# A change to a kernel

A Trainium2 kernel in Tile. Each change is traced through the code before it is run; then its result is given, and at the end why.

## The inputs

From the reference program:

~~~python
D_MODEL = 1024
BATCH = 1
SEQ = 1024
DEPTH = 1
EPS = 1e-6
POOL_WINDOWS = (2, 4, 8, 16)
N_POOL_GROUPS = len(POOL_WINDOWS)
POOL_WIDTH = D_MODEL // 2
POOL_GC = POOL_WIDTH // N_POOL_GROUPS
HEAD_DIM = 64
N_Q_HEADS = (D_MODEL // 2) // HEAD_DIM
N_KV_HEADS = 2
GROUP = N_Q_HEADS // N_KV_HEADS
ATTN_WIDTH = N_Q_HEADS * HEAD_DIM
KV_WIDTH = N_KV_HEADS * HEAD_DIM
WINDOW = 128
BLOCK = 128
NEG_INF = -1e30
ROPE_THETA = 500000.0
ROT_DIM = HEAD_DIM // 4
N_BRANCHES = 2
GATE_WIDTH = N_BRANCHES * D_MODEL
IN_SPLITS = (POOL_WIDTH, POOL_WIDTH + ATTN_WIDTH, POOL_WIDTH + ATTN_WIDTH + KV_WIDTH,
             POOL_WIDTH + ATTN_WIDTH + 2 * KV_WIDTH)
IN_WIDTH = POOL_WIDTH + ATTN_WIDTH + 2 * KV_WIDTH + GATE_WIDTH
D_FF = 4 * D_MODEL
kernel_name = "hybrid_pool_swa_sink_gated_block"
_drawn_inputs = setup_inputs
def setup_inputs(seed: int = 0) -> dict:
    key = jax.random.key(seed)
    ks = jax.random.split(key, 16)
    nrm = jax.random.normal
    f32 = jnp.float32
    def gain(k):
        return 1.0 + 0.1 * nrm(k, (DEPTH, D_MODEL), f32)
    return {
        "x": nrm(ks[0], (BATCH, SEQ, D_MODEL), f32),
        "g_mix_pre": gain(ks[1]),
        "w_in": nrm(ks[2], (DEPTH, D_MODEL, IN_WIDTH), f32) * D_MODEL ** -0.5,
        "b_in": 0.02 * nrm(ks[3], (DEPTH, IN_WIDTH), f32),
        "w_pool": nrm(ks[4], (DEPTH, N_POOL_GROUPS, POOL_GC, POOL_GC), f32) * POOL_GC ** -0.5,
        "pool_scale": 1.0 + 0.1 * nrm(ks[5], (DEPTH, POOL_WIDTH), f32),
        "attn_sinks": 0.5 * nrm(ks[6], (DEPTH, N_Q_HEADS), f32),
        "w_branch_pool": nrm(ks[7], (DEPTH, POOL_WIDTH, D_MODEL), f32) * POOL_WIDTH ** -0.5,
        "w_branch_attn": nrm(ks[8], (DEPTH, ATTN_WIDTH, D_MODEL), f32) * ATTN_WIDTH ** -0.5,
        "w_out": nrm(ks[9], (DEPTH, D_MODEL, D_MODEL), f32) * D_MODEL ** -0.5,
        "g_mix_post": gain(ks[10]),
        "g_mlp_pre": gain(ks[11]),
        "w_up": nrm(ks[12], (DEPTH, D_MODEL, D_FF), f32) * D_MODEL ** -0.5,
        "w_down": nrm(ks[13], (DEPTH, D_FF, D_MODEL), f32) * D_FF ** -0.5,
        "g_mlp_post": gain(ks[14]),
    }
def setup_inputs(seed=0):
    import zlib
    import numpy as np
    out = dict(_drawn_inputs(seed))
    spreads = {}
    factors = {'b_in': 3.3, 'attn_sinks': 8.0}
    for name, (base, spread) in spreads.items():
        noise = np.random.default_rng([zlib.crc32(name.encode()), seed]).standard_normal(out[name].shape)
        drawn = base * np.exp(spread * noise) if base else spread * noise
        out[name] = __import__('jax').numpy.asarray(drawn.astype(out[name].dtype))
    for name, factor in factors.items():
        out[name] = (out[name] * factor).astype(out[name].dtype)
    return out
~~~

## The kernel

This version passes the check below. Parts that the changes do not touch are left out, as marked.

~~~python
import numpy as np
from contextlib import ExitStack
import concourse.bass as bass
import concourse.tile as tile
from concourse import mybir
from concourse._compat import with_exitstack
F32 = mybir.dt.float32
F32R = mybir.dt.float32r
AF = mybir.ActivationFunctionType
ALU = mybir.AluOpType
AX = mybir.AxisListType
P = 128
S = 1024
D = 1024
NT = S // P
NK = D // P
EPS = 1e-6
NEG = -1e30
WINDOWS = (2, 4, 8, 16)
NH = 8
HD = 64
ROT = 16
THETA = 500000.0
F = 4096
NF = F // P
HEAD_ORDER = (0, 4, 1, 5, 2, 6, 3, 7)
PASSES = ((0, 0), (0, 1), (1, 0))
C_ID = 0
C_MASK = C_ID + P
C_COS = C_MASK + 2 * P
C_SIN = C_COS + NT * 8
C_CNT = C_SIN + NT * 8
C_N = C_CNT + 16
V_G = 0
V_BU = V_G + 8
V_BG = V_BU + 4
V_PS = V_BG + 16
V_GM = V_PS + 4
V_N = V_GM + 8
@with_exitstack
def block_kernel(ctx: ExitStack, tc, xt, x, consts, vecs, sinks, b_qkv, g_post, g_mlp_post,
                 w_qkv, w_u, w_g, w_pool, w_bp, w_ba, w_o, w_up, w_dn, x1_dram, spill, y_dram, wbp_dram, f_dram, r_dram, out):
    nc = tc.nc
    act, dve, pool, pe = nc.scalar, nc.vector, nc.gpsimd, nc.tensor
    cp = ctx.enter_context(tc.tile_pool(name="cp", bufs=1))
    bcp = ctx.enter_context(tc.tile_pool(name="bcp", bufs=2))
    st = ctx.enter_context(tc.tile_pool(name="st", bufs=3))
    wp = ctx.enter_context(tc.tile_pool(name="wp", bufs=6))
    sp = ctx.enter_context(tc.tile_pool(name="sp", bufs=3))
    psa_pool = tc.tile_pool(name="psa", bufs=1, space=bass.MemoryType.PSUM)
    psum = {"pool": psa_pool.__enter__(), "bufs": {"sc": 1, "at": 3, "mm": 3}}
    z_dram, u_dram = (spill[i:j] for i, j in ((0, 16), (16, 20)))
    sum_dram = [[spill[i] for i in rows] for rows in ((20,), (21,), (22, 28), (23, 29, 30, 31))]
    t_dram = {n: spill[24 + i].rearrange("p (k n) -> p k n", n=512)
              for i, n in enumerate(("T1", "T3", "T2", "T4"))}
    cnt = [0]
    def nm(s):
        cnt[0] += 1
        return f"{s}_{cnt[0]}"
    def stage(shape):
        return st.tile([P] + shape, F32, tag="st", name=nm("st"))
    def wslot(shape):
        return wp.tile([P] + shape, F32R, tag="wh", name=nm("wh"))
    yp_pool = tc.tile_pool(name="yy", bufs=4, side="right")
    yy = yp_pool.__enter__()
    ga_ = ctx.enter_context(tc.tile_pool(name="ga", bufs=6))
    ap_pool = tc.tile_pool(name="ap", bufs=1)
    ap_ = ap_pool.__enter__()
    def at(tag, bufs, shape, dt=F32):
        return ap_.tile([P] + shape, dt, tag=tag, name=nm(tag), bufs=bufs)
    def bank(tag, shape=None):
        return psum["pool"].tile([P] + (shape or [512]), F32, tag=tag, name=nm(tag), bufs=psum["bufs"][tag])
    def small(n=8, tag="sm"):
        return sp.tile([P, n], F32, tag=tag, name=nm(tag))
    def flat(t):
        return t.rearrange("p a b -> p (a b)")
    def f32(ap):
        return ap.bitcast(F32)
    def split(hi, lo, src, eng=dve, first=None):
        if first is None:
            act.copy(hi, src)
        else:
            first.tensor_copy(hi, src)
        eng.tensor_tensor(lo, src, f32(hi), ALU.subtract)
    def rsqrt(out_r, sums, n):
        s = small()
        act.activation(s[:, :n], sums, AF.Sqrt, scale=1.0 / D, bias=eps)
        ms = small()
        dve.tensor_scalar(ms[:, :n], sums, 1.0 / D, EPS, ALU.mult, ALU.add)
# ... lines 90 to 99 left out
    ROOT_D = D ** -0.5
# ... lines 101 to 119 left out
    cst = cp.tile([P, C_N], F32, name="cst")
    vec = cp.tile([P, V_N], F32, name="vec")
    ssq = cp.tile([P, NT], F32, name="ssq")
    ms1 = cp.tile([P, NT], F32, name="ms1")
    eps_y = cp.tile([P, NT], F32, name="eps_y")
    cp.tile([P, 40], F32, name="room")
    snk = cp.tile([P, NH], F32, name="snk")
    nsnk = cp.tile([P, NH], F32, name="nsnk")
    r1 = cp.tile([P, NT], F32, name="r1")
    eps = cp.tile([P, 1], F32, name="eps")
    dve.memset(eps, EPS)
    pad = sp.tile([P, 32], F32, name="pad", bufs=1)
# ... lines 132 to 134 left out
    warm = small(1, "warm")
    act.activation(warm, eps, AF.Identity)
    ident = cst[:, C_ID:C_ID + P]
    from_prev = cst[:, C_MASK:C_MASK + P].bitcast(mybir.dt.uint32)
    own_t = cst[:, C_MASK + P:C_MASK + 2 * P]
    neg = pad[:, :1]
    def bcast(src, n):
        t = bcp.tile([P, 1024], F32, tag="bc", name=nm("bc"))
        nc.sync.dma_start(t[:, :n], src.unsqueeze(0).broadcast_to([P, n]))
        return t
    xpool = tc.tile_pool(name="xp", bufs=16, side="right", reuse_waits="tile")
# ... lines 146 to 148 left out
    zeros = xp.tile([P, 2, 512], F32R, tag="x", name="zeros")
    dve.memset(f32(zeros[:, 0, :]), 0.0)
    def mm_q(n, k, bq):
        for j, (xh, h) in enumerate(PASSES):
            pe.matmul(bq, xs_[k][n // 4][:, xh, n % 4 * P:(n % 4 + 1) * P], wq[k][:, h, :],
                      start=k == 0 and j == 0, stop=k == NK - 1 and j == 2)
    def bkv_of(n):
        return bkv[n // 2 * 2][:, n % 2, :] if n < 4 else bkv[n][:, 0, :]
    def mm_kv(n, k, joint=False):
        for j, (xh, h) in enumerate(PASSES):
            pe.matmul(bkv_of(n), xs_[k][n // 4][:, xh, n % 4 * P:(n % 4 + 1) * P],
                      wkv[k // 2][:, h, k % 2, :], start=k == 0 and j == 0 and not (joint and n % 2),
                      stop=k == NK - 1 and j == 2 and not (joint and n % 2 == 0))
# ... lines 162 to 167 left out
    def token_square(n):
        t = at("s8", 3, [D])
        nc.sync.dma_start(t, x[n])
        act.activation(t, t, AF.Square, accum_out=ssq[:, n:n + 1])
    def cast_x(t, xs, gk, c, o):
        d = slice(c.start - o, c.stop - o)
        act.activation(t[:, 0, d], xs[:, c], AF.Identity, scale=gk)
        dve.scalar_tensor_tensor(t[:, 1, d], xs[:, c], gk, f32(t[:, 0, d]), ALU.mult, ALU.subtract)
    QUARTER, FIRST, SECOND = slice(0, 128), slice(0, 512), slice(512, 1024)
    REST = slice(128, 512)
    owed_x = []
    for k in range(NK):
# ... lines 180 to 192 left out
        if k < 2:
            owed_x.append((k, xs))
        elif k == 2:
            for k_, x_ in owed_x:
                nc.sync.dma_start(x_[:, SECOND], xt[k_][:, SECOND])
        halves_ = [xp.tile([P, 2, 512], F32R, tag="x", name=nm("x")) for _ in range(2)]
        gk = vec[:, V_G + k:V_G + k + 1]
        q = wslot([2, 512]) if k < 6 else ga_.tile([P, 2, 512], F32R, tag="ga", name=nm("wq"))
        if k % 2 == 0:
            wkv.append(ga_.tile([P, 2, 2, 256], F32R, tag="ga", name=nm("wkv")))
        kv = wkv[-1]
        xs_.append(halves_)
        if k == 0:
            split(q[:, 0, :], q[:, 1, :], ws[:, :512])
# ... lines 207 to 218 left out
        if k >= 2:
            token_square(k - 2)
        wq.append(q)
        for n in range(4):
            mm_q(n, k, bq[n])
# ... lines 224 to 236 left out
    def pre_qkv(n):
        tf = yy.tile([P, 1024], F32, tag="y", name=nm("y")) if n in (2, 3) else at("qkv", 3, [1024])
# ... lines 239 to 247 left out
        b = sp.tile([P, 10, 2, 8], F32, tag="rb", name=nm("rb"), bufs=1)
# ... lines 249 to 254 left out
    def split_v(src, tag, bufs):
        t = at(tag, bufs, [2, 2, HD], F32R)
        split(t[:, :, 0, :], t[:, :, 1, :], src, pool, pool)
        return t.rearrange("p a l d -> p a (l d)")
# ... lines 259 to 283 left out
    SCALE = HD ** -0.5
    def wide(ap):
        return ap.unsqueeze(1).unsqueeze(1).broadcast_to([P, 2, 2, P])
# ... lines 287 to 304 left out
    def score_prev(n, g):
        s4, other = prev.pop((n, g))
        dve.copy_predicated(s4, wide(from_prev), other)
    def softmax_max(n):
        s8 = scores[n].rearrange("p a b k -> p (a b) k")
        nmx, es, den = (sp.tile([P, NH], F32, tag=t, name=nm(t)) for t in ("nmx", "es", "den"))
        dve.tensor_reduce(nmx, s8, AX.X, ALU.max)
        dve.scalar_tensor_tensor(nmx, nmx, -SCALE, nsnk, ALU.mult, ALU.min)
        dve.tensor_tensor(es, snk, nmx, ALU.add)
        soft[n] = s8, nmx, es, den
    def softmax_exp(n, heads):
        s8, nmx, es, den = soft[n]
        if heads[0] == 0:
            act.activation(es, es, AF.Exp)
        for h in heads:
            act.activation(s8[:, h], s8[:, h], AF.Exp, scale=SCALE, bias=nmx[:, h:h + 1], accum_out=den[:, h:h + 1])
    def softmax_scale(n):
        s8, nmx, es, den = soft.pop(n)
        dve.tensor_tensor(den, den, es, ALU.add)
        dve.reciprocal(den, den)
        dve.tensor_tensor(s8, s8, den.unsqueeze(2).broadcast_to([P, NH, P]), ALU.mult)
    probs = {}
    def attend_t(n):
        s8 = scores.pop(n)
        pt = [at("s4", 4, [NH, P], F32R) for _ in range(2)]
        for kv in range(2):
            b = bank("at", [4, P])
            for m in range(4):
                pe.transpose(b[:, m], s8[:, kv, m], ident)
            split(*(t[:, 4 * kv:4 * kv + 4] for t in pt), b)
        probs[n] = pt, None
    def attend_own(n):
        if n:
            pt = probs[n][0]
            pc = [at("s4", 4, [NH, P], F32R) for _ in range(2)]
            for t, s in zip(pc, pt):
                dve.tensor_tensor(t, f32(s), own_t.unsqueeze(1).broadcast_to([P, NH, P]), ALU.mult)
            probs[n] = pt, pc
    def attend_v(n):
        pt, pc = probs.pop(n)
        yt = yy.tile([P, 2, 4, P], F32, tag="y", name=nm("yt"))
# ... lines 346 to 357 left out
    rb = bcp.tile([P, 1024], F32, tag="bc", name="rb_all")
    def make_rb():
        nc.sync.dma_start(r_dram.rearrange("n p -> p n"), r1)
        nc.sync.dma_start(rb, r_dram.rearrange("n p -> (n p)").unsqueeze(0).broadcast_to([P, S]))
    def load_w(src, shape):
        ws = stage(shape)
        nc.sync.dma_start(ws, src)
        hi, lo = wslot(shape), wslot(shape)
        split(hi, lo, ws)
        return hi, lo
    def mm_fm(bs, whi, wlo, rhs, nk):
        for k in range(nk):
            for th in range(2):
                for hl in range(2):
                    pe.matmul(bs[th], whi[:, k, :], rhs(k, hl, th), start=k == 0 and hl == 0, stop=False)
            for th in range(2):
                pe.matmul(bs[th], wlo[:, k, :], rhs(k, 0, th), start=False, stop=k == nk - 1)
    def xr(k, hl, th):
        return xs_[k][th][:, hl, :]
    OPERAND = {1: "B11", 2: "B21", 3: "B22", 4: "T4", 5: "T1", 6: "T2", 7: "T3"}
    class Pairs:
        def __init__(self, src, big, result, close_first, close0, close1):
            self.src, self.big, self.result = src, big, result
            self.close_first, self.close0, self.close1 = close_first, close0, close1
            self.X = {n: [None] * 4 for n in OPERAND.values()}
            self.raw, self.w, self.sums, self.f0, self.b1 = {}, {}, {}, {}, {}
        def sum_tile(self, p):
            return ga_.tile([P, 2, 4, P], F32, tag="ga", name=nm("ws"))
        def load(self, f, t=None):
            t = stage([NK, P]) if t is None else t
            nc.sync.dma_start(t, self.src[f])
            self.raw[f] = t
        def operand(self, p, i):
            r0, r1_ = self.raw[2 * p], self.raw.get(2 * p + 1)
            if i in (5, 6, 3):
                if p not in self.sums:
                    self.sums[p] = self.sum_tile(p)
                    dve.tensor_tensor(self.sums[p][:, 0], r1_[:, :4], r1_[:, 4:], ALU.add)
                src, s2 = self.sums[p][:, 0], self.sums[p][:, 1]
                if i == 6:
                    dve.tensor_tensor(s2, src, r0[:, :4], ALU.subtract)
                    src = s2
                elif i == 3:
                    src = r0[:, 4:]
                    dve.tensor_tensor(src, src, s2, ALU.subtract)
            elif i == 7:
                src = r0[:, :4]
                dve.tensor_tensor(src, r0[:, :4], r1_[:, :4], ALU.subtract)
            else:
                src = r0[:, :4] if i == 1 else r0[:, 4:] if i == 2 else r1_[:, 4:]
            t = self.big([2, 4, P]) if i in (5, 6, 7) and p else wslot([2, 4, P])
            split(t[:, 0], t[:, 1], src)
            self.w[p, i] = t
        def prepare(self, p):
            self.load(2 * p)
            self.operand(p, 1)
            self.operand(p, 2)
        def mm(self, b, p, i, kts=range(4), after=False):
            w, xo = self.w[p, i], self.X[OPERAND[i]]
            for kt in kts:
                for j, (wh, xh) in enumerate(PASSES):
                    pe.matmul(b, w[:, wh, kt, :], xo[kt][:, xh, :], start=not after and kt == 0 and j == 0,
                              stop=kt == 3 and j == 2, skip_group_check=after)
        def m1(self, p, b, f=None):
            self.b1[p] = b
            self.mm(b, p, 1)
            self.f0[p] = self.result() if f is None else f
            act.copy(self.f0[p][:, 512:], b)
        def m2(self, p):
            b = self.b1.pop(p)
            self.mm(b, p, 2, after=True)
            self.close_first(self.f0[p][:, :512], b)
        def rest(self, p, f1, b6, b7, b5, done=(), side=lambda: None, b4=None):
            f0 = self.f0.pop(p)
            u2 = f0[:, 512:]
# ... lines 433 to 461 left out
    def flush(todo):
        while todo:
            todo.pop(0)()
    def ar(shape):
        return ga_.tile([P] + shape, F32R, tag="ga", name=nm("ar"))
    def load_u(gi):
        ws = stage([NK, P])
        nc.sync.dma_start(ws, w_u[gi])
        def parts():
            wu[gi] = wslot([NK, P]), wslot([NK, P])
            split(*wu[gi], ws)
        between[1].append(parts)
    def load_wb(gi):
        ws = stage([D])
        nc.sync.dma_start(ws, w_bp[gi])
        def parts():
            hi, lo = wb[gi] = wslot([D]), wslot([D])
            sc = vec[:, V_PS + gi:V_PS + gi + 1]
            act.activation(hi, ws, AF.Identity, scale=sc)
            dve.scalar_tensor_tensor(lo, ws, sc, f32(hi), ALU.mult, ALU.subtract)
        between[0].append(parts)
    def shifted(gi, i):
        src = sum_dram[gi][i - 1] if i else u_dram[gi]
        pool.dma_start(sum_dram[gi][i][:, 1 << i:], src[:, :S - (1 << i)], accum_op=ALU.add)
    def u_half(gi, th):
        if th == 0:
            ut[gi] = ga_.tile([P, S], F32, tag="ga", name=nm("u"))
# ... lines 489 to 505 left out
    def wb_half(gi, dj):
        if dj == 0:
            wt[gi] = ga_.tile([P, D], F32, tag="ga", name=nm("wt"))
# ... lines 509 to 514 left out
        def out():
            act.copy(t[:, sl], b)
            if dj == 1:
                nc.sync.dma_start(wbp_dram[:, :, gi, :].rearrange("m c n -> c m n"),
                                  t.rearrange("c (m n) -> c m n", n=P))
        between[dj].append(out)
    ut, wt, wpts, held = {}, {}, [], [False]
    def others():
        for n in range(4, NT):
# ... lines 524 to 536 left out
            if n == 4:
                late.append(lambda: pre_qkv(4))
            else:
                pre_qkv(n)
        wps = stage([4, P])
        nc.sync.dma_start(wps, w_pool)
        between[0].append(lambda: split(wpt[:, 0], wpt[:, 1], wps))
        wpt = bcp.tile([P, 2, 4, P], F32R, tag="bc", name="wpt")
        wpts.append(wpt)
        for gi in (3, 2, 1, 0):
            load_wb(gi)
            if gi:
                load_u(gi - 1)
            yield from u_half(gi, 0)
            for g, i in {2: ((3, 0),), 1: ((3, 1), (2, 0)), 0: ((3, 2), (2, 1), (1, 0))}.get(gi, ()):
                shifted(g, i)
            if gi < 3:
                yield from wb_half(gi + 1, 1)
            yield from u_half(gi, 1)
            for g, i in {2: ((3, 1),), 1: ((3, 2), (2, 1)), 0: ((3, 3),)}.get(gi, ()):
                nc.sync.dma_start(sum_dram[g][i], sum_dram[g][i - 1], max_dma_last_dim=4096)
            yield from wb_half(gi, 0)
        yield from wb_half(0, 1)
    def release():
        held[0] = False
        while len(held) > 1:
            flush(between[held.pop()])
    stream = others()
    owed = [0.0]
    def fill(t):
        owed[0] += t
        while owed[0] > 0:
            c = next(stream, None)
            if c is None:
                owed[0] = 0.0
                return
            owed[0] -= c
    def pool_in(gi, u, t):
        w, bias, step = WINDOWS[gi], vec[:, V_BU + gi:V_BU + gi + 1], 1 << len(sum_dram[gi])
        act.activation(u, u, AF.Identity, bias=bias)
        while step < w:
            n = y_place()
            dve.tensor_tensor(n[:, step:], t[:, step:], t[:, :S - step], ALU.add)
            dve.tensor_copy(n[:, :step], t[:, :step])
            t, step = n, 2 * step
        edge = t[:, :w - 1]
        dve.scalar_tensor_tensor(edge, edge, float(w), cst[:, C_CNT:C_CNT + w - 1], ALU.mult, ALU.mult)
        act.activation(t, t, AF.Identity, bias=bias, scale=1.0 / w)
        dve.tensor_tensor(u, t, u, ALU.subtract)
    def y_place():
        return flat(yy.tile([P, 2, 512], F32, tag="y", name=nm("t")))
    def gate_first(f, b):
        dve.tensor_tensor(f, b, rb[:, :512], ALU.mult)
    def gate_close(m, f):
        act.activation(f, f, AF.Sigmoid, bias=vec[:, V_BG + m:V_BG + m + 1])
        nc.scalar.dma_start(z_dram[m], f)
    def gate_close0(m, f):
        dve.tensor_tensor(f[:, 512:], f[:, 512:], rb[:, 512:], ALU.mult)
        gate_close(m, f)
    def gate_close1(m, f):
        dve.tensor_tensor(f, f, rb, ALU.mult)
        gate_close(m, f)
    def gate_result():
        return flat(yy.tile([P, 2, 512], F32, tag="y", name=nm("z")))
    gt = Pairs(w_g, ar, gate_result, gate_first, gate_close0, gate_close1)
    raw_x = {}
    def load_x(kt, place):
        for k in (kt, 4 + kt):
            t = place()
            nc.sync.dma_start(t, xt[k])
            raw_x.setdefault(kt, []).append(t)
    def build_gate(kt, place):
        ab = raw_x.pop(kt)
        act.activation(ab[0], ab[0], AF.Identity, scale=vec[:, V_G + kt:V_G + kt + 1])
        gb = vec[:, V_G + 4 + kt:V_G + 5 + kt]
        a0, a1, b0, b1 = (t[:, th * 512:(th + 1) * 512] for t in ab for th in range(2))
# ... lines 613 to 616 left out
        yield
        for name, src in (("T2", b1), ("T1", a0), ("T3", a1), ("T4", b0)):
            t = place()
            split(t[:, 0, :], t[:, 1, :], src)
            gt.X[name][kt] = t
        yield
    for kt in range(4):
        for n, (k, th) in (("B11", (kt, 0)), ("B21", (4 + kt, 0)), ("B22", (4 + kt, 1))):
            gt.X[n][kt] = xs_[k][th]
    LOW, HIGH = range(4), range(4, 8)
    with tc.manual_schedule(engines={mybir.EngineType.PE, mybir.EngineType.DVE, mybir.EngineType.Activation}):
# ... lines 628 to 658 left out
        for n in range(NT):
# ... lines 660 to 683 left out
            if n == 6:
                load_x(0, lambda: at("qkv", 3, [S]))
            elif n == 7:
                gt.prepare(0)
# ... lines 688 to 696 left out
        load_x(1, lambda: ga_.tile([P, S], F32, tag="ga", name=nm("xr")))
        for _ in build_gate(0, lambda: xp.tile([P, 2, 512], F32R, tag="x", name=nm("T"))):
# ... lines 699 to 701 left out
    psum["pool"] = ctx.enter_context(tc.tile_pool(name="ps", bufs=4, space=bass.MemoryType.PSUM,
                                                reuse_waits="tile"))
    psum["bufs"] = {"at": 4, "mm": 4}
    gp_pool = tc.tile_pool(name="gp", bufs=17, reuse_waits="tile")
    gp = gp_pool.__enter__()
    def g32(shape):
        return gp.tile([P] + shape, F32, tag="g", name=nm("g"))
    def gr(shape):
        return gp.tile([P] + shape, F32R, tag="g", name=nm("gr"))
    def negate(names, kh, th):
        t = bcp.tile([P, 2, 512], F32, tag="bc", name=nm("neg"))
        nc.sync.dma_start(t, y_dram[th][:, 2 * kh:2 * kh + 2])
        act.activation(t, t, AF.Identity, scale=-1.0)
        for name in names:
            pool.dma_start(t_dram[name], t)
    def add(name, src):
        pool.dma_start(t_dram[name], src, accum_op=ALU.add, max_dma_last_dim=4096)
    def quad_sums(part):
        if part == 0:
            negate(("T1", "T3"), 0, 1)
            add("T3", y_dram[1][:, 2:4])
            add("T1", y_dram[0][:, 0:2])
        else:
            negate(("T4",), 1, 0)
            pool.dma_start(t_dram["T2"], t_dram["T3"], max_dma_last_dim=4096)
            add("T2", y_dram[0][:, 0:2])
            add("T4", t_dram["T2"])
    NG0, NHELD = 8, 6
    def first(p):
        gt.m1(p, bank("mm"), g32([S]) if 2 <= p < NHELD else None)
    def second(p):
        gt.m2(p)
        if p >= NHELD:
            nc.scalar.dma_start(z_dram[2 * p], gt.f0.pop(p))
    def later_builds():
        for kt in (1, 2, 3):
            yield from build_gate(kt, lambda: gr([2, 512]))
    with tc.manual_schedule(engines={mybir.EngineType.PE, mybir.EngineType.DVE, mybir.EngineType.Activation,
                                     mybir.EngineType.SP}):
        builds = later_builds()
        gt.load(6)
        gt.load(8)
        load_x(2, lambda: g32([S]))
        first(0)
        first(1)
        for p in range(NG0):
# ... lines 748 to 760 left out
            if p == 1:
                load_x(3, lambda: ga_.tile([P, S], F32, tag="ga", name=nm("xr")))
            if p + 5 < NG0:
                gt.load(2 * p + 10)
            elif p < 5:
                gt.load(p - 3)
            elif p == 6:
                gt.load(2)
                gt.load(3, g32([NK, P]))
    shifted(3, 3)
    shifted(0, 0)
    def x32(shape):
        return xp.tile([P] + shape, F32, tag="x", name=nm("q"))
    def x_place(shape):
        return xp.tile([P] + shape, F32R, tag="x", name=nm("wo"))
    def b32(shape):
        return bcp.tile([P] + shape, F32, tag="bc", name=nm("ws"))
    class Halves:
        PRODUCT = {1: ("A11", "B11"), 2: ("A12", "B21"), 3: ("S4", "B22"), 4: ("A22", "T4"),
                   5: ("S1", "T1"), 6: ("S2", "T2"), 7: ("S3", "T3")}
        def __init__(self, w, quad, base):
            self.w, self.quad, self.base = w, quad, base
            self.raw, self.ops, self.wraw, self.wops, self.tmp, self.x = {}, {}, {}, {}, {}, {}
        def load(self, name):
            q = {"B11": (0, 0), "B21": (1, 0), "B22": (1, 1)}.get(name)
            self.raw[name] = x32([2, 512])
            nc.sync.dma_start(self.raw[name], self.quad(*q) if q else t_dram[name])
        def split(self, name, place):
            raw, (hi, lo) = self.raw.pop(name), (place([2, 512]), place([2, 512]))
            self.ops[name] = hi, lo
            if name in ("T1", "T4"):
                act.activation(hi, raw, AF.Identity, scale=-1.0)
                dve.scalar_tensor_tensor(lo, raw, -1.0, f32(hi), ALU.mult, ALU.subtract)
            else:
                split(hi, lo, raw)
        def load_w(self, p):
            r = stage([2, 4, P])
            nc.sync.dma_start(r, self.w[2 * p:2 * p + 2].rearrange("m p k n -> p m k n"))
            self.wraw[p] = r
        def weights(self, p):
            r = self.wraw.pop(p)
            a11, a12, a21, a22 = (r[:, m, 2 * k:2 * k + 2] for m in range(2) for k in range(2))
            t = b32([4, 2, P])
            dve.tensor_tensor(t[:, 0], a21, a22, ALU.add)
            dve.tensor_tensor(a21, a11, a21, ALU.subtract)
            dve.tensor_tensor(t[:, 1], t[:, 0], a11, ALU.subtract)
            dve.tensor_tensor(t[:, 2], a12, t[:, 1], ALU.subtract)
            rh, rl = wslot([4, 2, P]), wslot([4, 2, P])
            sh, sl = ar([3, 2, P]), ar([3, 2, P])
            def splits():
                split(rh, rl, r.rearrange("p m (h k) n -> p (m h) k n", h=2))
                split(sh, sl, t[:, :3])
            self.wops[p] = {n: (h[:, i], l[:, i]) for n, h, l, i in (
                ("A11", rh, rl, 0), ("A12", rh, rl, 1), ("S3", rh, rl, 2), ("A22", rh, rl, 3),
                ("S1", sh, sl, 0), ("S2", sh, sl, 1), ("S4", sh, sl, 2))}
            return splits
        def mm(self, b, p, i, after=False):
            wn, xn = self.PRODUCT[i]
            w, xo = self.wops[p][wn], self.ops[xn]
            for kt in range(2):
                for j, (wh, xh) in enumerate(PASSES):
                    pe.matmul(b, w[wh][:, kt, :], xo[xh][:, kt, :], start=not after and kt == 0 and j == 0,
                              stop=kt == 1 and j == 2, skip_group_check=after)
        def bank(self, p):
            return bank("at" if p % 2 == 0 else "mm")
        def first(self, p):
            z = zg[self.base, p]
            x, t = self.bank(p), g32([2, 512])
            self.x[p], self.tmp[p] = x, t
            self.mm(x, p, 1)
            act.copy(t[:, 0], x)
            b = self.bank(p)
            self.mm(b, p, 2)
            dve.tensor_tensor(t[:, 1], t[:, 0], b, ALU.add)
            dve.tensor_tensor(z[0][:, 0], z[0][:, 0], t[:, 1], ALU.mult)
        def rest(self, p, sides, between):
            z, x, t, t2 = zg[self.base, p], self.x.pop(p), self.tmp.pop(p), g32([2, 512])
            y = self.bank(p)
            self.mm(y, p, 5)
# ... lines 840 to 854 left out
            dve.tensor_tensor(z[0][:, 1], z[0][:, 1], x, ALU.mult)
    ba = Halves(w_ba, lambda kh, th: y_dram[th][:, 2 * kh:2 * kh + 2], 8)
    zg, ysp, dif = {}, {}, {}
    def gate_pair(base, j):
        zg[base, j] = [g32([2, 512]) for _ in range(2)]
        for th, t in enumerate(zg[base, j]):
            nc.sync.dma_start(t, z_dram[base + 2 * j:base + 2 * j + 2, :, th * 512:(th + 1) * 512]
                              .rearrange("m p n -> p m n"))
    def branch(w, rhs, base, m):
        if m % 2 == 0:
            gate_pair(base, m // 2)
        z = zg[base, m // 2]
        whi, wlo = load_w(w, [4, P])
        bs = [bank("mm"), bank("mm")]
        mm_fm(bs, whi, wlo, rhs, 4)
        for th in range(2):
            dve.tensor_tensor(z[th][:, m % 2], z[th][:, m % 2], bs[th], ALU.mult)
    def pool_load(gi):
        dif[gi] = [yy.tile([P, S], F32, tag="y", name=nm("d")) for _ in range(2)]
        for t, src in zip(dif[gi], (u_dram[gi], sum_dram[gi][-1])):
            nc.sync.dma_start(t, src)
    def pool_split(gi):
        hi = xp.tile([P, S], F32R, tag="x", name=nm("yphi"))
        lo = xp.tile([P, S], F32R, tag="x", name=nm("yplo"))
        u, t = dif.pop(gi)
        pool_in(gi, u, t)
        split(hi, lo, u)
        ysp[gi] = hi, lo
    W_Q = {(a, b): w_o[4 * b:4 * b + 4, :, 512 * a:512 * a + 512] for a in range(2) for b in range(2)}
    def wo_load(quad, place, behind=None):
        ts = [place([2, 512]) for _ in range(2)]
        for t in ts if behind else ():
            pool.tensor_copy(t[:, 0, :1], behind[:, 0, :1])
        for j, t in enumerate(ts):
            nc.sync.dma_start(t, W_Q[quad][2 * j:2 * j + 2].rearrange("k p n -> p k n"))
        return ts
    def wo_add(ts, quad):
        for j, t in enumerate(ts):
            pool.dma_start(t, W_Q[quad][2 * j:2 * j + 2].rearrange("k p n -> p k n"), accum_op=ALU.add)
    def a32(shape):
        return ga_.tile([P] + shape, F32, tag="ga", name=nm("s1"))
    def bc32(shape):
        return bcp.tile([P] + shape, F32, tag="bc", name=nm("s3"))
    def xq32():
        return flat(x32([2, 512]))
    def nothing():
        pass
    PAIR = (6, 7, 5, 4, 3)
    with tc.manual_schedule(engines={mybir.EngineType.SP, mybir.EngineType.Pool}):
        extra = {(0, 2): lambda: quad_sums(0), (1, 0): lambda: quad_sums(1),
                 (4, 2): lambda: w_todo.append(ba.weights(0)),
                 (5, 1): lambda: ba.load("B11"), (5, 3): lambda: ba.load("B21"),
                 (5, 4): lambda: (ba.load("B22"), ba.split("B11", x_place)),
                 (6, 0): lambda: (ba.load("T1"), ba.split("B21", x_place)),
                 (6, 2): lambda: (ba.load("T2"), ba.split("B22", gr)),
                 (6, 4): lambda: w_todo.pop()(),
                 (7, 0): lambda: ba.split("T1", x_place),
                 (7, 1): lambda: w_todo.append(ba.weights(1)),
                 (7, 2): lambda: (ba.load("T3"), ba.split("T2", gr)),
                 (7, 3): lambda: (ba.load("T4"), ba.split("T3", gr))}
        w_todo = []
        for i in (5, 4, 3):
            gt.operand(0, i)
        for p in range(8):
            if NHELD <= p + 1 < 8:
                gt.f0[p + 1] = gate_result()
                nc.sync.dma_start(gt.f0[p + 1], z_dram[2 * p + 2])
            if p + 2 < 8:
                gt.load(2 * p + 4)
                gt.load(2 * p + 5, None if p in (0, 2) else g32([NK, P]))
            if p == 4:
                ba.load_w(0)
            elif p == 6:
                ba.load_w(1)
            elif p == 7:
                gate_pair(8, 0)
            order, steps = iter(PAIR), iter(range(9))
            def side():
                k = next(steps)
                if p < 7:
                    i = next(order, None)
                    if i:
                        gt.operand(p + 1, i)
                extra.get((p, k), nothing)()
            tag = "at" if p % 2 == 0 else "mm"
            gt.rest(p, gate_result(), bank(tag), bank(tag), bank(tag), side=side, b4=None if p else bank("mm"))
        ba.load_w(2)
        ba.first(0)
        gate_pair(8, 1)
        w_todo.pop()()
        ba.first(1)
        ba.split("T4", x_place)
        def w_next(p):
            if p + 2 < 4:
                w_todo.append(ba.weights(p + 2))
        def w_split(p):
            if w_todo:
                w_todo.pop()()
        for p in range(4):
            if p < 1:
                ba.load_w(p + 3)
            if p < 2:
                gate_pair(8, p + 2)
# ... lines 958 to 960 left out
            elif p == 3:
                wo_add(sums, (1, 1))
            ba.rest(p, (nothing if p < 0 else lambda: w_next(p), nothing, lambda: w_split(p),
                        lambda: pool_split(p) if p < 3 else None),
                    (lambda: ba.first(p + 2)) if p < 2 else nothing)
    gop, wop = {}, {}
    def split_pairs(srcs, place, behind=None):
        ops = [(place([2, 512]), place([2, 512])) for _ in srcs]
        for hi, _ in ops if behind else ():
            pool.tensor_copy(hi[:, 0, :1], behind[:, 0, :1])
        for (hi, lo), t in zip(ops, srcs):
            split(hi, lo, t)
        return ops
    def merge(j):
        for z, zp in zip(zg[8, j], zg.pop((0, j))):
            dve.tensor_tensor(z, z, zp, ALU.add)
    def merged(kh, th):
        return [zg[8, 2 * kh + j][th] for j in range(2)]
    def pooled(m, ks):
        if m not in pw:
# ... lines 981 to 999 left out
    for m in range(8):
# ... lines 1001 to 1006 left out
        for th in range(2):
# ... lines 1008 to 1013 left out
        if m == 0:
            wop[1] = split_pairs(wo_load((0, 0), stage), x_place)
        elif m == 2:
            wop[5] = split_pairs(sums, x_place, zg[0, 1][1])
            wo_add(sums, (0, 0))
        elif m in (4, 6):
            j = m // 2 - 2
            gop.setdefault(1, []).extend(split_pairs(b11[j:j + 1], gr))
            dve.tensor_tensor(b11[j], b11[j], b12[j], ALU.subtract)
    gop[5] = split_pairs(b11, ar)
    xpool.__exit__(None, None, None)
    xqpool = tc.tile_pool(name="xq", bufs=4, side="right", reuse_waits="tile")
    xq = xqpool.__enter__()
    opool = tc.tile_pool(name="wo", bufs=12, side="right", reuse_waits="tile")
    wo = opool.__enter__()
    def o_place(shape):
        return wo.tile([P] + shape, F32R, tag="wo", name=nm("wo"))
    def xq_tile(shape, dt=F32R, name="x1"):
        return xq.tile([P] + shape, dt, tag="x1", name=nm(name))
    def yy_tile(shape, dt=F32R, name="x1"):
        return yy.tile([P] + shape, dt, tag="y", name=nm(name))
    def mean_sq(src_halves, junk_halves):
        a = small(2, "sq")
        for i in range(2):
            act.activation(junk_halves[i], src_halves[i], AF.Square, scale=ROOT_D, accum_out=a[:, i:i + 1])
        b = small()[:, :1]
        dve.tensor_scalar(b, a[:, 0:1], EPS, None, ALU.add)
        r = small(1, "rr")
        rsqrt_sum(r, a[:, 1:2], b)
        return r
    def halves(t):
        return t[:, :512], t[:, 512:]
    hs = [None] * NT
    def wo_mm(i, bs, after=False, blocks=()):
        for t in range(4):
            for kt in range(4):
                for j, (gh, wh) in enumerate(PASSES):
                    pe.matmul(bs[t], gop[i][kt // 2][gh][:, kt % 2, t * P:(t + 1) * P], wop[i][kt // 2][wh][:, kt % 2],
                              start=not after and kt == 0 and j == 0, stop=kt == 3 and j == 2, skip_group_check=after)
                if (t, kt) in blocks:
                    build_first(*blocks[t, kt])
            yield t
    def out_post(n, second):
        t = hs[n]
        src = t[:, :512], second
        xs = stage([D])
        nc.sync.dma_start(xs, x[n])
        r = mean_sq(src, (junk_o, junk_o))
        for dj in range(2):
            sl = slice(dj * 512, (dj + 1) * 512)
            dve.scalar_tensor_tensor(t[:, sl], src[dj], r, gpost_b[:, sl], ALU.mult, ALU.mult)
        dve.tensor_tensor(xs, xs, t, ALU.add)
        nc.sync.dma_start(x1_dram[n], xs)
        act.activation(t, xs, AF.Identity, scale=r1[:, n:n + 1])
    def square_x1(n):
        t = stage([D])
        nc.sync.dma_start(t, x1_dram[n])
        act.activation(t, t, AF.Square, scale=ROOT_D, accum_out=ms1[:, n:n + 1])
    def close_eps():
        dve.tensor_scalar(ms1, ms1, EPS, None, ALU.add)
        dve.tensor_tensor(eps_y, r1, r1, ALU.mult)
        dve.tensor_tensor(eps_y, eps_y, ms1, ALU.mult)
        dve.tensor_tensor(eps_y, eps_y, eps_y, ALU.mult)
        dve.tensor_scalar(eps_y, eps_y, EPS, None, ALU.mult)
    def gain(k):
        return vec[:, V_GM + k:V_GM + k + 1]
    def split_gain(t, src, k):
        act.activation(t[:, 0, :], src, AF.Identity, scale=gain(k))
        dve.scalar_tensor_tensor(t[:, 1, :], src, gain(k), f32(t[:, 0, :]), ALU.mult, ALU.subtract)
    raw = [None] * 4
    def tr_block(th, k, tag="at"):
        b = bank(tag, [4, P])
        for i in range(4):
            pe.transpose(b[:, i, :], hs[4 * th + i][:, k * P:(k + 1) * P], ident)
        return flat(b)
    def build_first(kt, h):
        if h == 0:
            raw[kt] = ga_.tile([P, 2, 512], F32, tag="ga", name=nm("raw"))
        k = 4 * h + kt
        b = tr_block(0, k, "at" if h else "mm")
        t = gr([2, 512])
        split_gain(t, b, k)
        act.activation(raw[kt][:, h, :], b, AF.Identity, scale=gain(k))
        X["B21" if h else "B11"][kt] = t
    def build_second(kt):
        b12, b22 = tr_block(1, kt), tr_block(1, 4 + kt)
# ... lines 1100 to 1102 left out
        act.activation(t3, b12, AF.Identity, scale=gain(kt))
# ... lines 1104 to 1111 left out
    def second_parts(kt, parts):
        for name, src in parts:
            t = (xq_tile([2, 512], name=name) if kt == 0 else
                 fp.tile([P, 2, 512], F32R, tag="T", name=nm(name)))
            split(t[:, 0, :], t[:, 1, :], src)
            X[name][kt] = t
    def build_third(kt):
        second_parts(kt, (("T1", raw[kt][:, 0, :]), ("T4", raw[kt][:, 1, :])))
    def up_close_first(f, b):
        act.activation(f, b, AF.Relu)
    f_odd = {}
    def up_close0(m, f):
        act.activation(f[:, 512:], f[:, 512:], AF.Relu)
        act.activation(f, f, AF.Square)
        def store():
            g = f_odd.pop(m + 1)
            t = g32([2, 512])
            s4 = bcp.tile([P, 1024], F32, tag="bc", name=nm("s4"))[:, :512]
# ... lines 1130 to 1140 left out
    def flush():
        while stores:
            stores.pop()()
    def up_close1(m, f):
        act.activation(f, f, AF.Relu)
        act.activation(f, f, AF.Square)
        f_odd[m] = f
        nc.scalar.dma_start(f_dram[m // 2][:, 2:4, :], f.rearrange("p (a b) -> p a b", b=512))
    def up_big(shape):
        return yy_tile(shape, name="wx")
    class UpPairs(Pairs):
        def sum_tile(self, p):
            return bcp.tile([P, 2, 4, P], F32, tag="bc", name="ws_first") if p == 0 else super().sum_tile(p)
    up = UpPairs(w_up, up_big, lambda: g32([S]), up_close_first, up_close0, up_close1)
    X = up.X
# ... lines 1156 to 1176 left out
    junk_o = bcp.tile([P, 1024], F32, tag="bc", name="junk_o")[:, :512]
# ... lines 1178 to 1205 left out
    fpool = tc.tile_pool(name="fp", bufs=12, side="right", reuse_waits="tile")
    fp = fpool.__enter__()
    NP = NF // 2
    NF0 = 7
    A_OF = {1: 0, 7: 1, 2: 2, 4: 3, 5: 4, 6: 5, 3: 6}
    B_OF = {"B11": (0, 0), "B12": (0, 1), "B21": (1, 0), "B22": (1, 1)}
    NS = NF // 4
# ... lines 1213 to 1215 left out
    def f_block(c, s_):
        return f_rows[s_, c]
    def w_block(name, s_):
        h, dj = B_OF[name]
        return w_rows[s_, h][:, :, dj * 512:(dj + 1) * 512]
    for p in range(3, NF0):
        up.load(2 * p, fp.tile([P, NK, P], F32, tag="T", name=nm("wr")))
# ... lines 1223 to 1227 left out
    def first_kt(kt):
        up.mm(b6, 0, 6, (kt,))
        up.mm(b7, 0, 7, (kt,))
# ... lines 1231 to 1265 left out
    def load_pair(p):
        up.load(2 * p)
        up.load(2 * p + 1, g32([NK, P]))
    load_pair(1)
    up.rest(0, bcp.tile([P, S], F32, tag="bc", name="f1_first"), b6, b7, bank("at"), done=(6, 7),
# ... lines 1271 to 1303 left out
    rpool = tc.tile_pool(name="rp", bufs=24, side="right", reuse_waits="tile")
    rp = rpool.__enter__()
    dl = ctx.enter_context(tc.tile_pool(name="dl", bufs=16, reuse_waits="tile"))
    def acc4(name):
        return [dl.tile([P, 512], F32, tag="acc", name=nm(name), bufs=16) for _ in range(4)]
    def raw_tile():
        return dl.tile([P, 2, 512], F32, tag="raw", name=nm("raw"), bufs=4)
    sq = sp.tile([P, 2, NT], F32, tag="fsq", name="fsq", bufs=1)
    rr = sp.tile([P, NT], F32, tag="frr", name="frr", bufs=1)
    junk = dl.tile([P, 512], F32, tag="junk", name="junk", bufs=1)
    res, xf = {}, {}
    def resident(name, s_):
        t = rp.tile([P, 2, 512], F32, tag="w", name=nm(name))
        nc.sync.dma_start(t, w_block(name, s_))
        res[name, s_] = t
    def streamed(name, s_):
        t = raw_tile()
        nc.sync.dma_start(t, w_block(name, s_))
        return t
# ... lines 1323 to 1336 left out
                dve.tensor_tensor(wt, res["B12", s_], wt, ALU.subtract)
# ... lines 1338 to 1344 left out
                dve.tensor_tensor(wt, res["B22", s_], wt, ALU.subtract)
            elif i == 7:
                wt = res["B12", s_]
                dve.tensor_tensor(wt, res["B22", s_], wt, ALU.subtract)
            else:
                wt = streamed("B21", s_)
                dve.tensor_tensor(wt, wt, res["B11", s_], ALU.subtract)
# ... lines 1352 to 1356 left out
    def down_mm(i, s_, bs, after, order):
        for s2, k2, t in order:
            fo, wo_ = opers[i, s2]
            for j, (fh, wh) in enumerate(PASSES):
                pe.matmul(bs[t], fo[fh][:, k2, t * P:(t + 1) * P], wo_[wh][:, k2, :],
                          start=not after and s2 == 0 and k2 == 0 and j == 0,
                          stop=s2 == NS - 1 and k2 == 1 and j == 2, skip_group_check=after)
    def fin_sq(n, dj, v):
        act.activation(junk, v, AF.Square, scale=ROOT_D, accum_out=sq[:, dj, n:n + 1])
    def fin_gain(dj, o, v):
        dve.tensor_tensor(o, v, gfin_b[:, dj * 512:(dj + 1) * 512], ALU.mult)
    def fin_half(n, dj, v):
        fin_sq(n, dj, v)
        fin_gain(dj, v, v)
    def load_x1(n):
        t = rp.tile([P, 2, 512], F32, tag="w", name=nm("xf"))
        nc.sync.dma_start(flat(t), x1_dram[n])
        xf[n] = t
    def add_eps(ns, dj):
        dve.tensor_tensor(sq[:, dj, ns], sq[:, dj, ns], eps_y[:, ns], ALU.add)
    def fin_out(n, hv):
        for dj in (1, 0):
            o = xf[n][:, dj, :]
            dve.scalar_tensor_tensor(o, hv[dj][n % 4], rr[:, n:n + 1], o, ALU.mult, ALU.add)
            (nc.scalar if dj and n == NT - 1 else nc.sync).dma_start(out[n][:, dj * 512:(dj + 1) * 512], o)
    PRODUCTS = (1, 5, 6, 3, 7, 2, 4)
    LATE = 3
# ... lines 1384 to 1386 left out
    AHEAD = 2
# ... lines 1388 to 1444 left out
    def fm(w, nm_):
        kk = w.shape[0] // P
        return c(w.reshape(kk, P, nm_, P).transpose(2, 1, 0, 3))
# ... lines 1448 to 1483 left out
def kernel(**inputs):
# ... lines 1485 to 1488 left out
    for name, arr in _layout(inputs):
        arrays[f"in_{name}_dram"] = np.ascontiguousarray(arr)
        args.append(nc.dram_tensor(f"in_{name}_dram", arr.shape, F32, kind="ExternalInput").ap())
    x1 = nc.dram_tensor("x1_dram", (NT, P, D), F32, kind="Internal").ap()
    spill = nc.dram_tensor("spill_dram", (32, P, S), F32, kind="Internal").ap()
    yd = nc.dram_tensor("y_dram", (2, P, 4, 512), F32, kind="Internal").ap()
    wbp = nc.dram_tensor("wbp_dram", (8, P, 4, P), F32, kind="Internal").ap()
    fd = nc.dram_tensor("f_dram", (NF // 2, P, 7, 512), F32, kind="Internal").ap()
    rd = nc.dram_tensor("r_dram", (NT, P), F32, kind="Internal").ap()
    out = nc.dram_tensor("out_0_dram", (NT, P, D), F32, kind="ExternalOutput").ap()
# ... lines 1499 to 1503 left out
~~~

## The check

Each version is built for the chip and then run in the instruction-level simulator with its race detector on. The run must end, and the outputs must be finite and agree with the reference within bounds. A version can fail by a data race, a semaphore race, a deadlock, NaN or inf, wrong values, a read of memory that it has not written, or a refusal by the build. The simulator fills memory that was never written with NaN and refuses most reads of bytes that still belong to an earlier tile. Tile gives a tile its slot at its first write; tiles of one tag take their slots in the order in which the code first writes them, while other ready work may be reordered; a deadlock over slots is found when the kernel is built.

## Change 1, to the kernel above

~~~diff
--- before.py
+++ after.py
@@ -51,8 +51,6 @@
     psum = {"pool": psa_pool.__enter__(), "bufs": {"sc": 1, "at": 3, "mm": 3}}
     z_dram, u_dram = (spill[i:j] for i, j in ((0, 16), (16, 20)))
     sum_dram = [[spill[i] for i in rows] for rows in ((20,), (21,), (22, 28), (23, 29, 30, 31))]
-    t_dram = {n: spill[24 + i].rearrange("p (k n) -> p k n", n=512)
-              for i, n in enumerate(("T1", "T3", "T2", "T4"))}
     cnt = [0]
     def nm(s):
         cnt[0] += 1
@@ -708,24 +706,6 @@
         return gp.tile([P] + shape, F32, tag="g", name=nm("g"))
     def gr(shape):
         return gp.tile([P] + shape, F32R, tag="g", name=nm("gr"))
-    def negate(names, kh, th):
-        t = bcp.tile([P, 2, 512], F32, tag="bc", name=nm("neg"))
-        nc.sync.dma_start(t, y_dram[th][:, 2 * kh:2 * kh + 2])
-        act.activation(t, t, AF.Identity, scale=-1.0)
-        for name in names:
-            pool.dma_start(t_dram[name], t)
-    def add(name, src):
-        pool.dma_start(t_dram[name], src, accum_op=ALU.add, max_dma_last_dim=4096)
-    def quad_sums(part):
-        if part == 0:
-            negate(("T1", "T3"), 0, 1)
-            add("T3", y_dram[1][:, 2:4])
-            add("T1", y_dram[0][:, 0:2])
-        else:
-            negate(("T4",), 1, 0)
-            pool.dma_start(t_dram["T2"], t_dram["T3"], max_dma_last_dim=4096)
-            add("T2", y_dram[0][:, 0:2])
-            add("T4", t_dram["T2"])
     NG0, NHELD = 8, 6
     def first(p):
         gt.m1(p, bank("mm"), g32([S]) if 2 <= p < NHELD else None)
@@ -782,17 +762,18 @@
             self.w, self.quad, self.base = w, quad, base
             self.raw, self.ops, self.wraw, self.wops, self.tmp, self.x = {}, {}, {}, {}, {}, {}
         def load(self, name):
-            q = {"B11": (0, 0), "B21": (1, 0), "B22": (1, 1)}.get(name)
+            q = {"B11": (0, 0), "B12": (0, 1), "B21": (1, 0), "B22": (1, 1)}[name]
             self.raw[name] = x32([2, 512])
-            nc.sync.dma_start(self.raw[name], self.quad(*q) if q else t_dram[name])
+            nc.sync.dma_start(self.raw[name], self.quad(*q))
+        def combine(self, name, x, y, op, place):
+            t = self.raw[place]
+            dve.tensor_tensor(t, self.raw[x], self.raw[y], op)
+            del self.raw[place]
+            self.raw[name] = t
         def split(self, name, place):
-            raw, (hi, lo) = self.raw.pop(name), (place([2, 512]), place([2, 512]))
+            raw, (hi, lo) = self.raw[name], (place([2, 512]), place([2, 512]))
             self.ops[name] = hi, lo
-            if name in ("T1", "T4"):
-                act.activation(hi, raw, AF.Identity, scale=-1.0)
-                dve.scalar_tensor_tensor(lo, raw, -1.0, f32(hi), ALU.mult, ALU.subtract)
-            else:
-                split(hi, lo, raw)
+            split(hi, lo, raw)
         def load_w(self, p):
             r = stage([2, 4, P])
             nc.sync.dma_start(r, self.w[2 * p:2 * p + 2].rearrange("m p k n -> p m k n"))
@@ -901,17 +882,18 @@
         pass
     PAIR = (6, 7, 5, 4, 3)
     with tc.manual_schedule(engines={mybir.EngineType.SP, mybir.EngineType.Pool}):
-        extra = {(0, 2): lambda: quad_sums(0), (1, 0): lambda: quad_sums(1),
-                 (4, 2): lambda: w_todo.append(ba.weights(0)),
-                 (5, 1): lambda: ba.load("B11"), (5, 3): lambda: ba.load("B21"),
-                 (5, 4): lambda: (ba.load("B22"), ba.split("B11", x_place)),
-                 (6, 0): lambda: (ba.load("T1"), ba.split("B21", x_place)),
-                 (6, 2): lambda: (ba.load("T2"), ba.split("B22", gr)),
-                 (6, 4): lambda: w_todo.pop()(),
-                 (7, 0): lambda: ba.split("T1", x_place),
-                 (7, 1): lambda: w_todo.append(ba.weights(1)),
-                 (7, 2): lambda: (ba.load("T3"), ba.split("T2", gr)),
-                 (7, 3): lambda: (ba.load("T4"), ba.split("T3", gr))}
+        extra = {(4, 2): lambda: w_todo.append(ba.weights(0)),
+                 (5, 1): lambda: ba.load("B11"), (5, 2): lambda: ba.load("B12"), (5, 3): lambda: ba.load("B22"),
+                 (5, 4): lambda: (ba.load("B21"), ba.split("B11", x_place)),
+                 (6, 0): lambda: ba.combine("T1", "B12", "B11", ALU.subtract, "B11"),
+                 (6, 1): lambda: ba.split("B22", gr),
+                 (6, 2): lambda: ba.combine("T3", "B22", "B12", ALU.subtract, "B12"),
+                 (6, 3): lambda: ba.combine("T2", "B22", "T1", ALU.subtract, "B22"),
+                 (6, 4): lambda: (w_todo.pop()(), ba.split("B21", x_place)),
+                 (7, 0): lambda: ba.combine("T4", "B21", "T2", ALU.subtract, "B21"),
+                 (7, 1): lambda: (w_todo.append(ba.weights(1)), ba.split("T1", gr)),
+                 (7, 2): lambda: ba.split("T2", gr),
+                 (7, 3): lambda: ba.split("T3", gr)}
         w_todo = []
         for i in (5, 4, 3):
             gt.operand(0, i)
~~~

### Trace

1. The diff in order.
 - `t_dram` goes: names for spill rows 24 to 27.
 - `negate`, `add` and `quad_sums` go: one `bc` tile per `negate`, Pool DMAs, accumulates into DRAM.
 - `Halves.load` accepts only B11, B12, B21, B22, in tag `x` (16 slots).
 - `combine` is new: a DVE subtract between raw tiles in SBUF, result in place, renamed.
 - `split` no longer pops, and no longer negates T1 and T4.
 - The `extra` table is rewritten. T1's pair moves from `x_place` (tag `x`) to `gr` (tag `g`, `bufs=17`).

2. Is the algebra kept? Before, T1 in DRAM was -B12 + B11, negated at split: B12 - B11. T3 was -B12 + B22. T2 was T3 + B11 = B22 - B12 + B11. T4 was -B21 + T2, negated: B21 - T2. Now T1 = B12 - B11, T3 = B22 - B12, T2 = B22 - T1, which is B22 - B12 + B11, and T4 = B21 - T2. All four agree.

3. Does an in-place `combine` destroy a raw tile too early? B11 is split at (5,4) and overwritten at (6,0). B12 is read at (6,0) and overwritten at (6,2). B22 is split at (6,1), read at (6,2), overwritten at (6,3). B21 is split at (6,4), overwritten at (7,0). T1's raw form is read at (6,3) and split at (7,1). T2's is read at (7,0) and split at (7,2). T4 is split after the loop. Every name exists when read, and Tile orders the reads before the overwrite.

4. Are the subtracts legal? Both inputs are fp32 `[P,2,512]` tiles in SBUF from partition 0 with an exactly aligned output, so there is one start quadrant. The Trainium skill's page on VectorE warns only about two SBUF inputs in different quadrants. This place is clean.

5. Which waits leave with the removed blocks? The Pool DMAs wrote spill 24 to 27, which no other printed line uses: `sum_dram` has 20 to 23 and 28 to 31. The new loads read `y_dram` directly, as B11, B21 and B22 already did. `quad(0, 1)` is `y_dram[1][:, 0:2]`, shape [P,2,512], in bounds. The write in `attend_v` is partly left out, but the removed `negate` read the same part.

6. Do the step keys fire? Keys up to 4 were used at p = 5 and 6 and up to 3 at p = 7, and the new keys stay within that. The number of calls of `side` is partly unseen, yet the old keys already needed those indices.

7. Tag `x`. Gate operands B11 (4 tiles) and B21 (4) are finished with the first products. B22 and kt 0's T tiles stay until gate pair 7. So 8 slots are free. The new order is raw B11, B12, B22, B21 (4), B11's pair (6), B21's pair (8). T4's pair comes after the loop, when the gate's tiles end. It fits exactly, which explains why T1's pair left this tag.

8. Tag `g` during the gate: `later_builds` places T2, T1, T3, T4 for kt 1 to 3, which is 12 tiles alive to gate pair 7. With B22's pair and `gate_pair(8, 0)` that is 16. T1's pair must wait for gate products of p = 7. Those need no later `g` tile in the printed lines, so nothing here closes a cycle.

9. Tag `g` in the `ba` phase. Operands now: B22, T1, T2, T3, 8 tiles; before, 6. `PRODUCT` uses B22 in 3, T1 in 5, T2 in 6, T3 in 7, all inside `rest(p)`, so the last reads are in `rest(3)`. The `zg[8, j]` tiles are 2 per pair and are all read later by `merge` and `merged`, so none is released here.

10. First-write order by hand: the 8 operands and z(8,0): 10. `ba.first(0)`: t(0), 11. `gate_pair(8, 1)`: 13. `ba.first(1)`: t(1), 14. p = 0: `gate_pair(8, 2)`: 16. `rest(0)`: its `t2`, 17. Its `between` calls `first(2)`, giving t(2); t(0) and t2(0) die inside `rest(0)`. After it: 8 operands, 6 z, t(1), t(2) = 16.

11. p = 1: `gate_pair(8, 3)` needs 2 slots: 18 against 17. The tiles that might leave are t(1), whose use continues in `rest(1)`, t(2), whose use continues in `rest(2)`, and T1's pair, which leaves only after `mm(y, 3, 5)`. `rest(1)` then wants its own `t2`: 19. In the passing code the same place holds 6 + 8 + t(1) + t(2) + t2(1) = 17, exactly `bufs`. The change adds two and leaves `bufs=17`.

12. Can reordering save it? PE, DVE and ACT are not in the manual schedule here. t(1) is popped in `rest(1)`; its accesses are in left-out lines, so an early end before `t2` cannot be excluded. Even then: 8 + 8 + t(2) = 17, and t2(1) finds no slot until t(2) or T1 goes.

13. Could `mm(y, 3, 5)` run ahead and free T1? y(3) uses tag `mm` (4 banks), whose first writes go x(1), b(1), y(1) and any other of `rest(1)`, then x(3), b(3), then y(3). If `rest(1)` is stuck on its `t2`, x(1) and y(1) stay. x(3) and b(3) take the other two banks, and b(3) is released by `dve.tensor_tensor(t[:, 1], t[:, 0], b, ALU.add)`, which needs t(3), later in tag `g`. So y(3) has no bank and T1 is not freed: a cycle.

14. What about `rest(2)` releasing t(2) early? It uses tag `at`, and its own `t2` comes after t2(1) and t(3) in tag `g`. It helps only if the left-out lines finish with `t` before `t2` is written. That is the remaining uncertainty.

15. Other spaces: the `bc` tag loses the `negate` tiles, which only relaxes it; `wp` and the `ar` tiles are unchanged.

16. Weighing: values, legality, DRAM order and tag `x` close. Tag `g` does not: at `gate_pair(8, 3)` and `rest(1)` the demand is 18 and then 19 for 17 slots, where the old code had exactly 17. The holders are released only by work behind the blocked tiles, unless unseen lines release `t` early. The forecast is a slot deadlock found at build, with a pass as the alternative.

Verdict before the run: it deadlocks (chance of passing: 27 in 100).

### Result

The version deadlocked.

~~~text
DeadlockException: Deadlock detected!
Tile g_533_3324 (needed by I-3326, InstDMACopy from kernel.py::842) is waiting for a slot of tag 'g' of pool 'gp' (bufs=17); all of that tag's slots are held by g_487_3084, g_488_3085, g_508_3205, g_509_3206, g_511_3214, g_516_3237, g_517_3238, g_530_3299, g_532_3323, gr_480_3015, gr_481_3016, gr_498_3128, gr_499_3129, gr_500_3145, gr_501_3146, gr_502_3162, gr_503_3163.
Tile wh_563_3518 (needed by I-3519, InstTensorCopy from kernel.py::79) is waiting for a slot of tag 'wh' of pool 'wp' (bufs=6); all of that tag's slots are held by wh_494_3124, wh_495_3125, wh_523_3259, wh_524_3260, wh_539_3345, wh_540_3346.
Tile st_574_3591 (needed by I-3592, InstDMACopy from kernel.py::964) is waiting for a slot of tag 'st' of pool 'st' (bufs=3); all of that tag's slots are held by st_562_3516, st_566_3541, st_570_3566.
Tile mm_561_3477 (needed by I-3478, InstMatmult from kernel.py::803) is waiting for a slot of tag 'mm' of pool 'ps' (bufs=4); all of that tag's slots are held by mm_510_3213, mm_537_3332, mm_546_3387, mm_548_3396.
If the tiles on a line above must be live at the same time, raise bufs= for their tag or give some of them another tag.
  line 1481, in kernel: with tile.TileContext(nc) as tc:
~~~

## Trying a fix

Step 11 found it: `g_533_3324` is the second tile of `gate_pair(8, 3)`, the 18th for 17 slots. The two added holders are T1's pair, `gr_498_3128` and `gr_499_3129`, moved by the change. Returning that pair to tag `x` restores the passing count.

~~~diff
--- before.py
+++ after.py
@@ -892,5 +892,5 @@
                  (6, 4): lambda: (w_todo.pop()(), ba.split("B21", x_place)),
                  (7, 0): lambda: ba.combine("T4", "B21", "T2", ALU.subtract, "B21"),
-                 (7, 1): lambda: (w_todo.append(ba.weights(1)), ba.split("T1", gr)),
+                 (7, 1): lambda: (w_todo.append(ba.weights(1)), ba.split("T1", x_place)),
                  (7, 2): lambda: ba.split("T2", gr),
                  (7, 3): lambda: ba.split("T3", gr)}
~~~

Tag `g` falls back to 16 tiles after `gate_pair(8, 3)` and 17 with the next `t2`. Tag `x` already holds four raw tiles and two pairs beside eight gate tiles, so T1's pair must wait for kt 0's T tiles, released by products 6 and 7 of gate pair 7. Those products need no `x` tile, so no cycle is visible. The left-out part of `rest` is the remaining risk; a pass is likely. Chance of passing: 83 in 100.

The patched version passed the check.

The pass confirms that two slots of tag `x` serve T1's pair and that tag `g` then suffices; the order in which slots came free was not shown, and the patched version was not run on a chip. The forecast's "released by products 6 and 7" rests on the left-out part of `rest`. The patch cures the fault; it gives up only the change's move of T1's pair into `g`.

## Why change 1 failed

An operand's slots return only after its last product: `PRODUCT` gives T1 to product 5 of every p, so its pair outlives the four `gate_pair(8, j)` calls. A tile whose slot waits for work behind it deadlocks when the build allocates slots. Before the change `x_place` put this pair in `x`, so `g` kept the two slots that the late gate pair takes.

On a chip. The build stops while the instructions are being ordered, so no program exists and nothing reaches a chip.

The trace in hindsight. Step 11 decided it: 16 held, then two more tiles against 17 slots, and the build stops on exactly that gate pair's second tile. Step 13's bank list, "x(3) and b(3) take the other two banks", fits the four `mm` holders by their name order.

One inference is not borne out, in step 7: "It fits exactly, which explains why T1's pair left this tag". The patched version puts T1's pair in tag `x` with its 16 slots and passes, so that tag did not force it out; the pair can wait there for gate tiles to end.

Steps 12 and 14 rested on left-out lines of `rest`. The message shows t(1) and t(2) both still held when the build stops, so neither left early enough to help. The counts in steps 9 and 10 recompute. Step 4's "warns only" is too wide: the Trainium skill's page on VectorE also warns that a read after a write on the same engine needs a semaphore, which Tile supplies between the subtracts.

To carry over. When a change moves long-lived operands to another tag, recount that tag at its later peak, through the last product that reads them, with every tile first written in between. Here a tag already full at 17 gained two tiles that only work behind the blocked tile could release.
